# A change to a kernel

A Trainium2 kernel in Tile. Each change is traced through the code before it is run; then its result is given, and at the end why.

## The inputs

From the reference program:

~~~python
D_MODEL = 1024
BATCH = 1
SEQ = 2048
DEPTH = 1
D_MIX = D_MODEL
RWKV_WIDTH = D_MIX // 2
RWKV_HEAD_DIM = 64
RWKV_HEADS = RWKV_WIDTH // RWKV_HEAD_DIM
DECAY_LORA = 64
ICLR_LORA = 64
GATE_LORA = 128
GLA_V_WIDTH = D_MIX - RWKV_WIDTH
GLA_HEADS = 4
GLA_DV = GLA_V_WIDTH // GLA_HEADS
GLA_DK = GLA_DV // 2
GLA_K_WIDTH = GLA_HEADS * GLA_DK
GLA_GATE_LORA = 16
GLA_TAU = 16.0
GLA_CHUNK = 16
N_GROUPS = 4
EXPERTS_PER_GROUP = 8
N_EXPERTS = N_GROUPS * EXPERTS_PER_GROUP
TOP_K = 2
D_EXPERT = 512
MOE_BLOCK = 128
RMS_EPS = 1e-6
RWKV_GN_EPS = 64e-5
RWKV_SPLITS = (RWKV_WIDTH, RWKV_WIDTH, RWKV_WIDTH, DECAY_LORA, DECAY_LORA, ICLR_LORA, ICLR_LORA, GATE_LORA)
GLA_SPLITS = (GLA_K_WIDTH, GLA_K_WIDTH, GLA_V_WIDTH, GLA_GATE_LORA, GLA_GATE_LORA, GLA_V_WIDTH)
RWKV_COLS = sum(RWKV_SPLITS)
D_IN_PROJ = RWKV_COLS + sum(GLA_SPLITS)
kernel_name = 'bidir_hybrid_rwkv7_gla_hmoe'
~~~

The reference program's inputs, by name, type and shape:

~~~text
x: float32 [1, 2048, 1024]
ln1_w: float32 [1, 1024]
w_in: float32 [1, 1024, 3488]
rw_mu: float32 [1, 1920]
rw_w0_f: float32 [1, 512]
rw_w2_f: float32 [1, 64, 512]
rw_w0_b: float32 [1, 512]
rw_w2_b: float32 [1, 64, 512]
rw_a0_f: float32 [1, 512]
rw_a2_f: float32 [1, 64, 512]
rw_a0_b: float32 [1, 512]
rw_a2_b: float32 [1, 64, 512]
rw_g2: float32 [1, 128, 512]
rw_k_k: float32 [1, 512]
rw_k_a: float32 [1, 512]
rw_r_k: float32 [1, 8, 64]
rw_ln_w: float32 [1, 512]
rw_ln_b: float32 [1, 512]
gla_gw2_f: float32 [1, 16, 256]
gla_gb_f: float32 [1, 256]
gla_gw2_b: float32 [1, 16, 256]
gla_gb_b: float32 [1, 256]
gla_norm_w: float32 [1, 512]
w_out: float32 [1, 1024, 1024]
ln2_w: float32 [1, 1024]
moe_w_coarse: float32 [1, 1024, 4]
moe_b_coarse: float32 [1, 4]
moe_w_fine: float32 [1, 1024, 32]
moe_b_fine: float32 [1, 32]
moe_w_gate: float32 [1, 32, 1024, 512]
moe_w_up: float32 [1, 32, 1024, 512]
moe_w_down: float32 [1, 32, 512, 1024]
ln_f_w: float32 [1024]
~~~

## The kernel

This version passes the check below. Parts that the changes do not touch are left out, as marked.

~~~python
import math
from contextlib import ExitStack, nullcontext
import concourse.bass as bass
import concourse.tile as tile
from concourse import mybir
from concourse._compat import with_exitstack
from concourse.masks import make_identity
F32 = mybir.dt.float32
F16 = mybir.dt.float16
F32R = mybir.dt.float32r
I32 = mybir.dt.int32
AF = mybir.ActivationFunctionType
ALU = mybir.AluOpType
AX = mybir.AxisListType
PSUM = bass.MemoryType.PSUM
DRAM = bass.MemoryType.DRAM
T = 2048
D = 1024
NT = T // 128
CH = 64
NCH = T // CH
NP = 4
# ... lines 23 to 29 left out
NV = sum(n for _, n in VECS)
# ... lines 31 to 36 left out
def tile_kernel(ctx, tc, I, out, dbg=None, stop=99):
    nc = tc.nc
    V, S, G, P = nc.vector, nc.scalar, nc.gpsimd, nc.tensor
    dram = ctx.enter_context(tc.tile_pool(name="dram", bufs=1, space=DRAM))
    const = ctx.enter_context(tc.tile_pool(name="const", bufs=1))
# ... lines 42 to 44 left out
    sBG = dram.tile([NT, 128, 2, NP, 128], F32, name="sBG")
    sVT = dram.tile([NT, 128, 512], F32, name="sVT")
    sY = dram.tile([NT, 128, NP, 128], F32, name="sY")
    sW = dram.tile([NP, 2, 2, 64, 1024], F32, name="sW")
    sQ = dram.tile([NP, 2, 2, 64, 1024], F32, name="sQ")
    sLT = dram.tile([8, 128, 4, 256], F16, name="sLT")
    sGQ = dram.tile([NT, 128, 4, 256], F32, name="sGQ")
    sGV = dram.tile([NT, 128, 512], F32, name="sGV")
    sGL = dram.tile([64, T], F32, name="sGL")
    sGM = dram.tile([128, 4, NT, 2], F32, name="sGM")
    sOG = dram.tile([NT, 128, 4, 128], F32, name="sOG")
    sGO = dram.tile([NT, 128, 512], F32, name="sGO")
    sX2 = dram.tile([NT, 128, D], F32, name="sX2")
    sH = dram.tile([T, 2 * D], F16, name="sH")
    sT = dram.tile([2048 + 128, 32], I32, name="sT")
    sYb = dram.tile([2 * T, D], F32, name="sYb")
    idf = const.tile([128, 128], F32, name="idf")
    make_identity(nc, idf)
    bones = const.tile([128, 128], F32, name="bones")
    V.memset(bones, 0.0)
# ... lines 65 to 70 stand in the diff
    kks = const.tile([128, NP], F32, name="kks")
    hm = const.tile([128, 15], F32, name="hm")
    hw0 = const.tile([128, 2, NP], F32, name="hw0")
    ha0 = const.tile([128, 2, NP], F32, name="ha0")
    hka = const.tile([128, NP], F32, name="hka")
    oka = const.tile([128, NP], F32, name="oka")
    nwg = const.tile([128, 4], F32, name="nwg")
    VC = lambda nme, i=0: vec[:, VOFF[nme] + i:VOFF[nme] + i + 1]
    VS = lambda nme, n: vec[:, VOFF[nme]:VOFF[nme] + n]
    def rsqrt(pool, ss, scale, eps):
        v = pool.tile([128, 1], F32, name="rsv")
        y = pool.tile([128, 1], F32, name="rsy")
        u = pool.tile([128, 1], F32, name="rsu")
        V.tensor_scalar(v, ss, scale, eps, op0=ALU.mult, op1=ALU.add)
        S.activation(y, v, AF.Sqrt)
        V.reciprocal(y, y)
        V.scalar_tensor_tensor(u, y, v, y, op0=ALU.mult, op1=ALU.mult)
        V.tensor_scalar(u, u, -0.5, 1.5, op0=ALU.mult, op1=ALU.add)
        V.tensor_tensor(y, y, u, op=ALU.mult)
        return y
    pool = lambda name, bufs=1, **kw: tc.tile_pool(name=name, bufs=bufs, reuse_waits="tile", **kw)
# ... lines 92 to 95 left out
    xh = big.tile([128, 8, T], F16, name="xh")
    xl = big.tile([128, 8, T], F16, name="xl")
    def split(wh, wl, src):
        S.activation(wh, src, AF.Copy, scale=SW)
        V.scalar_tensor_tensor(wl, src, SW, wh, op0=ALU.mult, op1=ALU.subtract)
    def weights(c0, wh, wl, n=128):
        for q in range(2):
            wr = wp.tile([128, 512], F32, name="wr", bufs=3).rearrange("p (k c) -> p k c", c=128)
            nc.sync.dma_start(wr[:, :, :n], I["w_in"][0, q * 512:(q + 1) * 512, c0:c0 + n].rearrange("(k p) c -> p k c", p=128))
            split(wh[:, 4 * q:4 * q + 4, 0:n], wl[:, 4 * q:4 * q + 4, 0:n], wr[:, :, :n])
    wsh = wp.tile([128, 4, 8, 128], F16, name="wsh", bufs=1)
    wsl = wp.tile([128, 4, 8, 128], F16, name="wsl", bufs=1)
    place = iter(range(1 << 20))
    def halves(c0):
        i = next(place) % 4
        weights(c0, wsh[:, i], wsl[:, i])
        return wsh[:, i], wsl[:, i]
    def block(wt, j):
        ps = pp.tile([128, 512], F32, name="ip")
        o = slice(j * 512, (j + 1) * 512)
        for i, (w, xx) in enumerate(((wt[0], xh), (wt[0], xl), (wt[1], xh))):
# ... lines 117 to 121 left out
    def pull(gen, n=1):
        for _ in range(n):
# ... lines 124 to 130 left out
    def stream(cts, fin):
        wts = [halves(ct * 128) for ct in cts]
        old = None
        for j in range(5):
            pf, qt = [], []
            for i in range(3):
                if j < 4:
                    p = lo.tile([128, 514], F32, name=f"pf{i}", bufs=2)
                    q = pch.tile([128, 512], F32, name=f"ch{i}")
                    ps = yield from block(wts[i], j)
                    S.activation(p[:, 1:513], ps, AF.Copy, scale=IS2)
                    S.activation(q, ps, AF.Identity, scale=oms[:, cts[i]:cts[i] + 1])
                    if j == 0:
                        G.memset(p[:, 0:1], 0.0)
                    else:
                        G.tensor_copy(p[:, 0:1], old[0][i][:, 512:513])
                    pf.append(p)
                    qt.append(q)
                if j > 0:
                    po, qo = old[0][i], old[1][i]
                    if j < 4:
                        G.tensor_copy(po[:, 513:514], pf[i][:, 1:2])
                    else:
                        G.memset(po[:, 513:514], 0.0)
# ... lines 155 to 189 left out
        S.activation(z, z, AF.Tanh, scale=0.5)
        V.tensor_scalar(z, z, 0.5, 0.5, op0=ALU.mult, op1=ALU.add)
        for pi in range(NP):
            ps = pm.tile([128, 512], F32, name="ms")
# ... lines 194 to 208 left out
        nc.scalar.dma_start(l1b, bass.AP(tensor=I["ln1_w"].tensor, offset=I["ln1_w"].offset, ap=[[0, 128], [1, D]]))
# ... lines 210 to 242 left out
                pv = pm.tile([128, 512], F32, name="ms")
# ... lines 244 to 256 left out
        for _ in L0:
# ... lines 258 to 264 left out
        pz = pm.tile([128, 512], F32, name="ms")
# ... lines 266 to 272 left out
        V.tensor_scalar(L, L, 0.5, 0.5, op0=ALU.mult, op1=ALU.add)
        V.tensor_tensor_scan(L, rmask, L, 0.0, op0=ALU.mult, op1=ALU.add)
# ... lines 275 to 324 left out
        pt = pm.tile([128, 4, 128], F32, name="ms")
# ... lines 326 to 330 left out
    def inverse(d, pi, go):
# ... lines 332 to 364 left out
        src = (go, qq[0])
        yield
        yield
        for i in range(2):
            yield
            ps = pm.tile([128, 16, 32], F32, name="ms")
# ... lines 371 to 376 left out
            src = (z, qq[1])
# ... lines 378 to 389 left out
            ps = pm.tile([128, 512], F32, name="ms")
# ... lines 391 to 397 left out
            ps = pm.tile([128, 512], F32, name="ms")
# ... lines 399 to 433 left out
        for pi in range(NP):
# ... lines 435 to 459 left out
        G.tensor_tensor(kf, kf, kb, op=ALU.add)
        V.scalar_tensor_tensor(kf, kf, VC("rw_r_k", pi), r[:, o], op0=ALU.mult, op1=ALU.mult)
        pb = pm.tile([128, 512], F32, name="ms")
# ... lines 463 to 467 left out
    for u, (pi, bi, d) in enumerate(units):
        if bi == 0 and d == 0:
            gos.append([sa.tile([128, 16, 32], F32, name=f"go{z}") for z in range(2)])
# ... lines 471 to 502 left out
    def decays(j, pd):
# ... lines 504 to 512 left out
            pz = pd.tile([128, 512], F32, name="ms")
# ... lines 514 to 517 left out
        S.activation(A_, A_, AF.Exp, scale=-1.0)
        yield
        S.activation(A_, A_, AF.Ln, bias=1.0)
        yield
        for i, (tl, d) in enumerate(un):
# ... lines 523 to 526 left out
            if d == 0:
                V.tensor_copy(gmx[:, i, :, 1], a3[:, :, 127])
                src = a3
            else:
                V.tensor_scalar(gmx[:, i, :, 1], a3[:, :, 127], -1.0, None, op0=ALU.mult)
                G.tensor_tensor(b, b, a, op=ALU.subtract)
                src = b3
            V.tensor_copy(gmx[:, i, :, 0], src[:, :, 63])
            V.tensor_tensor(b3, src, gmx[:, i, :, 0:1].to_broadcast([128, 4, 128]), op=ALU.subtract)
# ... lines 536 to 538 left out
        for i in range(4):
            S.activation(A_[:, i], B_[:, i], AF.Exp, scale=1.0 / 16)
            S.activation(B_[:, i], B_[:, i], AF.Exp, scale=-1.0 / 16)
            yield
    nxt = decays(0, pm)
    for _ in A:
        pull(nxt)
    for _ in nxt:
# ... lines 547 to 551 left out
    wcol = const.tile([128, NT, 2], F32, name="wcol")
    ovl = const.tile([1, 3, 64], I32, name="ovl")
    bcast = lambda a, n: bass.AP(tensor=a.tensor, offset=a.offset, ap=[[0, 128], [1, n]])
# ... lines 555 to 561 left out
    ps2 = pp2.enter_context(pool("ps2", 2, space=PSUM))
# ... lines 563 to 570 left out
    cur = {}
    def vload(s):
        res = []
        for d in range(2):
# ... lines 575 to 578 left out
            res.append(z)
        return res
    cur["uv"] = vload(0)
    for d in range(2):
        G.memset(cur["uv"][d][BR[d]], 0.0)
    def chain(s):
        last, second = s == NCH - 1, s >= NCH // 2
        ar, bt, uv = [], [], cur["uv"]
        tb = cl.tile([128, 8, 128], F32, name="tb")
        for d in range(2):
# ... lines 589 to 593 left out
            ar.append(z)
            eng.dma_start(tb[BR[d]], sG[d][c, BR[d]])
            if not last:
                z = cl.tile([128, 8, 64], F32, name=f"bt{d}")
                eng.dma_start(z, sBT[d][c].rearrange("p q (h k) -> p (q h) k", h=2))
                bt.append(z)
        if not last:
            cur["uv"] = vload(s + 1)
        if s % 2 == 0:
            cur["y"] = cq.tile([128, 2, NP, 128], F32, name="yt")
            if second:
                cur["l"] = cy.tile([128, 2, NP, 128], F32, name="yl")
                for d in range(2):
                    nc.scalar.dma_start(cur["l"][:, d], sY[chunk(d, s) // 2])
        yt = cur["y"]
        col = lambda d: slice(64 * (chunk(d, s) % 2), 64 * (chunk(d, s) % 2) + 64)
        bank = lambda n="xu": [ps2.tile([128, 4, 64], F32, name=n) for _ in range(2)]
        HD = [(hf, d) for hf in range(2) for d in range(2)]
        px = bank()
        for i in range(4):
            for hf, d in HD:
# ... lines 615 to 621 stand in the diff
        def yhalf(st):
            for q in range(NP):
                for d in range(2):
                    for hh in range(2):
                        h, o = 2 * q + hh, py[d][64 * hh:64 * hh + 64, q, :]
                        if st == 0:
                            with tc.issue_after(first[d, hh]) if (d, hh) in first else nullcontext():
                                m = P.matmul(o, uv[d][:, h, :], ar[d][:, h, 64:128], start=(d, hh) not in first, stop=False,
                                             skip_group_check=True)
                            first.setdefault((d, hh), m.ins)
# ... lines 632 to 634 left out
        if not last:
            for d in range(2):
                G.tensor_tensor(cur["uv"][d][BR[d]], uv[d][BR[d]], fd[BR[d], :, fcol(d, s)].unsqueeze(2).to_broadcast([64, 8, 64]), op=ALU.mult)
        yield
        pu = bank()
        for i in range(4):
            for hf, d in HD:
                h = 4 * hf + i
                P.matmul(pu[hf][BR[d], i, :], tb[BR[d], h, 0:64], xs[BR[d], h, :], start=True, stop=True)
        for hf in range(2):
            S.activation(uv[0][BR[0], 4 * hf:4 * hf + 4, :], pu[hf][BR[0]], AF.Copy)
            V.tensor_copy(uv[1][BR[1], 4 * hf:4 * hf + 4, :], pu[hf][BR[1]])
        yield
        if not last:
# ... lines 649 to 653 left out
            for hf, d in HD:
                o = cur["uv"][d][BR[d], 4 * hf:4 * hf + 4, :]
# ... lines 656 to 658 left out
        for d in range(2):
            o = yt[:, d, :, col(d)]
            if second:
                V.tensor_tensor(o, py[d], cur["l"][:, d, :, col(d)], op=ALU.add)
            else:
                S.activation(o, py[d], AF.Copy)
# ... lines 665 to 668 left out
    def post(s, yt):
# ... lines 670 to 675 left out
            pm = ps2.tile([128, 512], F32, name="ms")
# ... lines 677 to 680 left out
            pv = ps2.tile([128, 512], F32, name="ms")
# ... lines 682 to 686 left out
        S.activation(sq, sq, AF.Exp, scale=-0.5)
        yield
        V.tensor_tensor(y2, y2, sq, op=ALU.mult)
        for pi in range(NP):
            V.tensor_scalar(yt[:, :, pi, :], yt[:, :, pi, :], VC("rw_ln_w", pi), VC("rw_ln_b", pi), op0=ALU.mult, op1=ALU.add)
        yield
        for d in range(2):
            G.tensor_tensor(y2[:, d], y2[:, d], bg[:, d, 1], op=ALU.add)
            V.tensor_tensor(y2[:, d], y2[:, d], bg[:, d, 0], op=ALU.mult)
            todo.append((chunk(d, s) // 2, yt[:, d]))
# ... lines 697 to 700 left out
    def gla_in():
# ... lines 702 to 712 left out
            vs = wp.tile([128, 512], F32, name="wr", bufs=3)
# ... lines 714 to 722 left out
        wts = [halves(1920 + 256 * ai + 128 * tl) for tl, ai in cols]
# ... lines 724 to 728 left out
                    qs = wp.tile([128, 512], F32, name="wr", bufs=3)
# ... lines 730 to 737 left out
        for j in range(4):
            nxt = decays(j + 1, ps2) if j < 3 else iter(())
# ... lines 740 to 758 left out
        V.tensor_tensor(gf[f, lo_], gmid[f, hi_], gmid[f, lo_], op=ALU.subtract)
        V.tensor_tensor(gf[f, lo_], gf[f, lo_], gend[f, lo_], op=ALU.add)
        V.tensor_tensor(gf[b, hi_], gmid[b, lo_], gmid[b, hi_], op=ALU.subtract)
        V.tensor_tensor(gf[b, hi_], gf[b, hi_], gend[b, lo_], op=ALU.subtract)
        S.activation(gf, gf, AF.Exp, scale=1.0 / 16)
# ... lines 764 to 769 left out
            pk = ps2.tile([128, 4, 128], F32, name="ms")
# ... lines 771 to 779 left out
            pu = ps2.tile([128, 4, 128], F32, name="ms")
# ... lines 781 to 794 left out
                vl = wp.tile([128, 512], F32, name="wr", bufs=3)
# ... lines 796 to 801 left out
        for t in range(VH, NT - 1):
# ... lines 803 to 805 left out
    def gla_out():
        gw = pgl.enter_context(pool("gw", 2, side="right"))
        gps = pgl.enter_context(pool("gps", 2, space=PSUM, side="right"))
        ones = gw.tile([128, 128], F32, name="ones", bufs=1)
        V.memset(ones, 1.0)
        mF = gw.tile([128, 128], F32, name="mF", bufs=1)
        mB = gw.tile([128, 128], F32, name="mB", bufs=1)
        G.affine_select(out=mF, in_=ones, pattern=[[1, 128]], compare_op=ALU.is_ge, fill=0.0, base=0, channel_multiplier=-1)
        G.affine_select(out=mB, in_=ones, pattern=[[-1, 128]], compare_op=ALU.is_ge, fill=0.0, base=0, channel_multiplier=1)
        St, gf = gla["St"], gla["gf"]
        gl2 = {}
        def load(c):
            qk = gw.tile([128, 4, 256], F32, name="qk", bufs=3)
            nc.sync.dma_start(qk, sGQ[c])
            vt = gw.tile([128, 4, 128], F32, name="vf", bufs=3)
            nc.scalar.dma_start(vt, sGV[c].rearrange("p (h v) -> p h v", v=128))
            gl2[c] = qk, vt
        def scores(c):
            if c < NT - 1:
                V.tensor_tensor(St[b, c], St[b, c], St[b, c + 1], op=ALU.add)
                V.tensor_tensor(St[b, c], St[b, c], gf[b, c + 1].unsqueeze(2).to_broadcast([64, 4, 128]), op=ALU.mult)
            qk, vt = gl2.pop(c)
# ... lines 828 to 835 left out
            ab = gw.tile([128, 4, 128], F32, name="w1", bufs=1)
            V.tensor_tensor(at, pf, mF[:, None, :].to_broadcast([128, 4, 128]), op=ALU.mult)
            V.tensor_tensor(ab, pb, mB[:, None, :].to_broadcast([128, 4, 128]), op=ALU.mult)
            V.tensor_tensor(at, at, ab, op=ALU.add)
            gl2[c] = qk, vt, at
        def mixed(c):
            qk, vt, at = gl2.pop(c)
            if c % 2 == 1:
                gl2["o"] = gw.tile([128, 2, 512], F32, name="o2")
            po = ps2.tile([128, 4, 128], F32, name="ms")
# ... lines 846 to 851 left out
            S.activation(gl2["o"][:, c % 2], po2, AF.Copy)
            gl2[c] = gl2["o"], sq
        def normed(c):
            o2, sq = gl2.pop(c)
            if c % 2 == 1:
                gl2["r"] = gw.tile([128, 2, 512], F32, name="r2", bufs=1)
            r2 = gl2["r"]
            pv = ps2.tile([128, 512], F32, name="ms")
            P.matmul(pv, ones, sq, start=True, stop=True)
            V.tensor_scalar(r2[:, c % 2], pv, 1.0 / 128, 1e-6, op0=ALU.mult, op1=ALU.add)
            if c % 2 == 0:
                S.activation(r2, r2, AF.Ln)
                S.activation(r2, r2, AF.Exp, scale=-0.5)
                for q in range(2):
                    og = gw.tile([128, 512], F32, name="w3")
                    nc.sync.dma_start(og, sOG[c + q].rearrange("p h t -> p (h t)"))
                    V.tensor_tensor(o2[:, q], o2[:, q], r2[:, q], op=ALU.mult)
                    V.tensor_tensor(o2[:, q], o2[:, q], og, op=ALU.mult)
                nc.scalar.dma_start(sGO[c:c + 2].rearrange("c p x -> p c x"), o2)
        load(NT - 1)
        for j in range(NT + 2):
            if j < NT:
                scores(NT - 1 - j)
                yield
            if 0 < j <= NT:
                mixed(NT - j)
                yield
            if j > 1:
                normed(NT + 1 - j)
                yield
# ... lines 882 to 894 stand in the diff
            pxs.close()
            q1 = p4.enter_context(pool("q1", side="right"))
            woh = q1.tile([128, 8, D], F16, name="woh")
            wol = q1.tile([128, 8, D], F16, name="wol")
            emp = q1.tile([128, 32], I32, name="emp")
            G.memset(emp, 4 * T)
            nc.sync.dma_start(sT.rearrange("(p a) e -> p a e", p=128), emp[:, None, :].to_broadcast([128, NSLOT // 128, 32]))
            def out_weights():
                for k in range(8):
                    wr = q1.tile([128, D], F32, name="wor", bufs=2)
# ... lines 905 to 907 left out
            wrt = q1.tile([128, 8, 36], F32, name="wrt")
            nc.scalar.dma_start(wrt[:, :, 0:4], I["moe_w_coarse"][0].rearrange("(k p) c -> p k c", p=128))
            nc.scalar.dma_start(wrt[:, :, 4:36], I["moe_w_fine"][0].rearrange("(k p) c -> p k c", p=128))
            for k in range(8):
                V.tensor_scalar(wrt[:, k, :], wrt[:, k, :], VC("ln2_w", k), None, op0=ALU.mult)
            brt = q1.tile([128, 36], F32, name="brt")
            nc.scalar.dma_start(brt[:, 0:4], bcast(I["moe_b_coarse"], 4))
            nc.scalar.dma_start(brt[:, 4:36], bcast(I["moe_b_fine"], 32))
            l2b = q1.tile([128, D], F32, name="l2b")
# ... lines 917 to 924 stand in the diff
            G.affine_select(out=trih, in_=oneh, pattern=[[1, 128]], compare_op=ALU.is_ge, fill=0.0, base=-1, channel_multiplier=-1)
            V.memset(cnt, 0.0)
            F.append(gla_out())
            W.append(out_weights())
    while F or W:
        pull_all(F)
        pull_all(W)
    pgl.close()
    pgb.close()
    cx = p3.enter_context(pool("cx"))
    qs = p4.enter_context(pool("qs", 2, space=PSUM, side="right"))
    q2 = p4.enter_context(pool("q2", 2, side="right"))
    qr = p4.enter_context(pool("qr", 2, side="right"))
    sTf = sT.rearrange("s (e o) -> (s e) o", o=1)
    scat = []
    WT = 10
    GRP = (4, 4, 4, 2, 2)
    GR4 = max(GRP)
    ends = [sum(GRP[:i + 1]) for i in range(len(GRP))]
    if stop <= 2:
        nc.sync.dma_start(dbg["sMX"], sGO.rearrange("c p (h t) -> c p h t", h=4))
# ... lines 946 to 971 stand in the diff
            V.tensor_tensor(fs4[:, j], f[:, j].rearrange("p (g e) -> p e g", e=8),
                            og[:, j][:, None, :].to_broadcast([128, 8, 4]), op=ALU.mult)
        fs = qr.tile([128, GR4, 8], F32, name="fs")[:, 0:g]
# ... lines 975 to 1026 stand in the diff
            return ps2.tile([128, 512], F32, name="ms")[:, 0:n]
        return ps2.tile([128, 4, 64], F32, name=("xu", "yo")[next(spl) % 2]).rearrange("p a b -> p (a b)")[:, 0:n]
    order = []
    def outproj(t, yr):
        pos = len(order)
        order.append(t)
        gx = q2.tile([128, 4, 128], F32, name="gx", bufs=3)
        nc.sync.dma_start(gx, sGO[t].rearrange("p (h t) -> p h t", t=128))
        xt = q2.tile([128, D], F32, name="xo", bufs=3)
        nc.scalar.dma_start(xt, I["x"][0, t * 128:(t + 1) * 128, :])
        mh = q2.tile([128, 8, 128], F16, name="mh", bufs=3)
        ml = q2.tile([128, 8, 128], F16, name="ml", bufs=3)
        for z, o in ((gx, slice(4, 8)), (yr, slice(0, 4))):
            S.activation(mh[:, o], z, AF.Copy, scale=LSC)
            V.scalar_tensor_tensor(ml[:, o], z, LSC, mh[:, o], op0=ALU.mult, op1=ALU.subtract)
        ks = list(range(4, 8)) + list(range(4))
        for n in range(2):
            ps = qs.tile([128, 512], F32, name="po")
            for i, (a, w) in enumerate(((mh, woh), (ml, woh), (mh, wol))):
                for j, k in enumerate(ks):
# ... lines 1047 to 1049 left out
        cur["st"].append(nc.sync.dma_start(sX2[t], xt).ins)
        hT = q2.tile([128, 8, 128], F32, name="hT", bufs=HTB)
        for hf in range(2):
            pt = ps2.tile([128, 4, 128], F32, name="ms")
            for k in range(4):
                P.transpose(pt[:, k, :], xt[:, (hf * 4 + k) * 128:(hf * 4 + k + 1) * 128], idf)
            S.activation(hT[:, hf * 4:hf * 4 + 4, :], pt, AF.Copy)
        h2 = q2.tile([128, D], F32, name="h2")
        ss = q2.tile([128, 1], F32, name="ss")
        S.activation(h2, xt, AF.Square, accum_out=ss)
        rs = rsqrt(q2, ss, 1.0 / D, 1e-6)
        yield
        pl_ = small(36)
        for k in range(8):
            P.matmul(pl_, hT[:, k, :], wrt[:, k, :], start=(k == 0), stop=(k == 7))
        gi = next(i for i, z in enumerate(ends) if pos < z)
        t0 = ends[gi] - GRP[gi]
        if pos == t0:
            cur["lg"] = qr.tile([128, GR4, 36], F32, name="lg")
        V.scalar_tensor_tensor(cur["lg"][:, pos - t0, :], pl_, rs, brt, op0=ALU.mult, op1=ALU.add)
        if pos == ends[gi] - 1:
            routes.append(route(t0, cur["lg"][:, 0:GRP[gi]], GRP[gi]))
        V.scalar_tensor_tensor(h2, xt, rs, l2b, op0=ALU.mult, op1=ALU.mult)
        hh = q2.tile([128, 2, D], F16, name="hh")
        S.activation(hh[:, 0], h2, AF.Copy, scale=SW)
        V.scalar_tensor_tensor(hh[:, 1], h2, SW, hh[:, 0], op0=ALU.mult, op1=ALU.subtract)
        nc.sync.dma_start(sH[t * 128:(t + 1) * 128, :], hh.rearrange("p a d -> p (a d)"))
    def tiles():
        while len(order) < NT:
            if todo:
                yield from outproj(*todo.pop(0))
            yield
    cur["st"] = []
    todo, posts, routes, B = [], [post(NCH // 2 + 1, cur["y"])], [], tiles()
    for s in range(NCH // 2 + 2, NCH):
        cur["s"] = s
        for _ in chain(s):
            pull(B)
            pull_all(posts)
            pull_all(routes)
        if s % 2:
            posts.append(post(s, cur["y"]))
    cur["s"], cur["st"] = NCH, []
    while posts:
        pull_all(posts)
    p3.close()
    p5, p6 = ExitStack(), ExitStack()
    m1_ = p5.enter_context(pool("m1"))
    mp = {"wq": p6.enter_context(pool("wq", 4)), "wsp": [p6.enter_context(pool("wsp", 6))] * 6}
    wpl = iter(range(1 << 20))
    def weights_of(e, res, dyn=False):
        for i, (nme, kt) in enumerate((("moe_w_gate", 4), ("moe_w_up", 4), ("moe_w_down", 2))):
            src = I[nme][0, e] if not dyn else I[nme][0, bass.ds(e, 1)].rearrange("o k f -> (o k) f")
            for c in range(2):
                wr = mp["wq"].tile([128, 2048], F32, name="wr")
                nc.sync.dma_start(wr.rearrange("p (k f) -> p k f", k=kt),
                                  src[c * kt * 128:(c + 1) * kt * 128, :].rearrange("(k p) f -> p k f", p=128))
                whl = mp["wsp"][next(wpl) % len(mp["wsp"])].tile([128, 2, 2048], F16, name="whl")
                wh, wl = whl[:, 0], whl[:, 1]
                for q in range(2):
                    o = slice(1024 * q, 1024 * q + 1024)
                    split(wh[:, o], wl[:, o], wr[:, o])
                    yield
                res.append(tuple(z.rearrange("p (k f) -> p k f", k=kt) for z in (wh, wl)))
    wts = []
    W = weights_of(0, wts)
    while not pull(B):
        pull_all(routes)
        if len(order) >= WT and cur["st"]:
            with tc.issue_after(cur["st"].pop()):
# ... lines 1120 to 1125 stand in the diff
    p4.close()
    if stop <= 4:
        nc.sync.dma_start(dbg["sX2"], sX2)
        nc.sync.dma_start(dbg["sT"], sT)
        nc.sync.dma_start(dbg["wcol"], wcol)
        return
    ASC = 16.0
    if True:
        mw = p5.enter_context(pool("mw", 2, side="right"))
        ms = p5.enter_context(pool("ms", 2, space=PSUM))
# ... lines 1136 to 1157 stand in the diff
        ysc = []
        def scatter(dst, ix, src, bound):
            ins = G.indirect_dma_start(out=dst, out_offset=bass.IndirectOffsetOnAxis(ap=ix, axis=0), in_=src, in_offset=None,
                                       bounds_check=bound, oob_is_err=False)
            for o in ysc:
                tc.declare_no_dep(ins.ins, o.ins, reason="rows of different places")
            ysc.append(ins)
        def gather(tk, tk2=None):
            xg = mw.tile([128, 2 * D], F16, name="xg")
            G.indirect_dma_start(out=xg, out_offset=None, in_=sH[:, :], in_offset=bass.IndirectOffsetOnAxis(ap=tk, axis=0))
            if tk2 is None:
                return xg, None
            x2 = mw.tile([32, 2 * D], F16, name="xg2")
            G.indirect_dma_start(out=x2, out_offset=None, in_=sH[:, :], in_offset=bass.IndirectOffsetOnAxis(ap=tk2, axis=0))
            return xg, x2
        def expert(wts, xs, sc, sc2=None):
            xg, x2 = xs
            nt = 128 if x2 is None else 160
            hT = mw.tile([128, 2, 8, 160], F16, name="hTm")
            for a in range(2):
                for kq in range(2):
                    pt = ms.tile([128, 4, 160], F16, name="tr")
# ... lines 1180 to 1185 left out
                    ins = S.activation(o, pt[:, :, 0:nt], AF.Copy) if a == 0 else V.tensor_copy(o, pt[:, :, 0:nt])
                last["AV"[a]] = ins.ins
                yield
            ah = mw.tile([128, 4, 160], F16, name="ah")
            al = mw.tile([128, 4, 160], F16, name="al")
            for m in range(4):
                pg = ms.tile([128, 2, 160], F32, name="gu")
                for i in range(2):
                    j = 0
                    for a, hf in ((0, 0), (0, 1), (1, 0)):
                        for k in range(8):
                            P.matmul(pg[:, i, 0:nt], wts[2 * i + k // 4][a][:, k % 4, m * 128:(m + 1) * 128], hT[:, hf, k, 0:nt],
# ... lines 1198 to 1200 left out
                S.activation(sg[:, 0:nt], pg[:, 0, 0:nt], AF.Silu, scale=IS2)
                V.scalar_tensor_tensor(sg[:, 0:nt], pg[:, 1, 0:nt], IS2 * ASC, sg[:, 0:nt], op0=ALU.mult, op1=ALU.mult)
                last["A"] = S.activation(ah[:, m, 0:nt], sg[:, 0:nt], AF.Copy).ins
                last["V"] = V.tensor_tensor(al[:, m, 0:nt], sg[:, 0:nt], ah[:, m, 0:nt], op=ALU.subtract).ins
# ... lines 1205 to 1207 left out
            for n in range(2):
                pd = ms.tile([128, 512], F32, name="dn")
                j = 0
                for a, b in ((ah, 0), (al, 0), (ah, 1)):
                    for m in range(4):
                        P.matmul(pd, a[:, m, 0:128], wts[4 + m // 2][b][:, m % 2, n * 512:(n + 1) * 512], start=(j == 0), stop=(j == 11))
                        j += 1
                if n == 0:
                    last["A"] = S.activation(ym[:, 0:512], pd, AF.Copy, scale=dn).ins
                else:
                    last["V"] = V.tensor_scalar(ym[:, 512:1024], pd, dn, None, op0=ALU.mult).ins
                yield
            scatter(sYb[:, :], sc, ym, 2 * T - 1)
            if x2 is not None:
                pd = ms.tile([128, 256], F32, name="dr", bufs=1)
                j = 0
                for a, b in ((ah, 0), (al, 0), (ah, 1)):
                    for m in range(4):
                        for n in range(4):
                            P.matmul(pd[32 * n:32 * n + 32, :], a[:, m, 128:160], wts[4 + m // 2][b][:, m % 2, n * 256:(n + 1) * 256],
# ... lines 1228 to 1230 left out
                S.activation(yr, pd, AF.Copy, scale=dn)
                scatter(sY4, sc2, yr, 8 * T - 1)
            yield
        def overflow():
            nbk = m1_.tile([128, 32], F32, name="nbk")
            V.memset(nbk, 0.0)
            for j in range((T - CAP + 127) // 128):
                V.scalar_tensor_tensor(nbk, cnt, float(CAP + 128 * j), nbk, op0=ALU.is_gt, op1=ALU.add)
            on32 = m1_.tile([128, 32], F32, name="on32")
            V.memset(on32, 1.0)
            pend = m1_.tile([128, 32], F32, name="pend")
            V.tensor_tensor_scan(pend, on32, nbk, 0.0, op0=ALU.mult, op1=ALU.add)
            iob = m1_.tile([128, 64], F32, name="iob")
            G.iota(iob, pattern=[[1, 64]], base=0, channel_multiplier=0, allow_small_or_imprecise_dtypes=True)
            le = mp["wq"].tile([128, 2048], F32, name="wr")[0:1].rearrange("p (a b) -> p a b", b=32)
            V.tensor_tensor(le, pend[0:1, None, :].to_broadcast([1, 64, 32]), iob[0:1, :].unsqueeze(2).to_broadcast([1, 64, 32]),
                            op=ALU.is_le)
            ov = m1_.tile([1, 3, 64], F32, name="ov")
            V.tensor_reduce(ov[:, 0, :], le, axis=AX.X, op=ALU.add)
            V.tensor_scalar(ov[:, 0, :], ov[:, 0, :], 31.0, None, op0=ALU.min)
            V.tensor_tensor(le, le, nbk[0:1, None, :].to_broadcast([1, 64, 32]), op=ALU.mult)
            V.tensor_reduce(ov[:, 1, :], le, axis=AX.X, op=ALU.add)
            V.tensor_tensor(ov[:, 1, :], iob[0:1, :], ov[:, 1, :], op=ALU.subtract)
            V.tensor_scalar(ov[:, 1, :], ov[:, 1, :], 128.0, float(CAP), op0=ALU.mult, op1=ALU.add)
            V.tensor_scalar(ov[:, 1, :], ov[:, 1, :], float(NSLOT - 128), None, op0=ALU.min)
            V.tensor_copy(ov[:, 2, :], pend[0:1, 31:32].to_broadcast([1, 64]))
# ... lines 1257 to 1269 stand in the diff
            wts = nxt
            if e == 3:
                overflow()
        p6.close()
        fx = p5.enter_context(pool("fx"))
        xr = []
        lfb = fx.tile([128, D], F32, name="lfb")
        nc.sync.dma_start(lfb, bcast(I["ln_f_w"], D))
        for t in range(0, NT, 2):
            xr.append(fx.tile([128, 2, D], F32, name=f"xr{t}"))
            load = nc.sync.dma_start(xr[-1], sX2[t:t + 2].rearrange("t p d -> p t d"))
        with ExitStack() as p7:
            mp["wq"] = p7.enter_context(pool("wqo", 2))
            mp["wsp"] = [p7.enter_context(pool("wspo", 6))]
            with tc.issue_after(load.ins):
                nbr = nc.values_load(ovl[0:1, 2, 0:1], min_val=0, max_val=63)
            with tc.For_i(0, nbr, 1) as iv:
                er = nc.values_load(ovl[0:1, 0, bass.ds(iv, 1)], min_val=0, max_val=31)
                br = nc.values_load(ovl[0:1, 1, bass.ds(iv, 1)], min_val=0, max_val=NSLOT - 128)
                ido = mw.tile([128, 1], I32, name="ido")
                nc.sync.dma_start(ido, sT[bass.ds(br, 128), bass.ds(er, 1)])
                tko = mw.tile([128, 1], I32, name="tko")
                tokens(tko, ido)
                wts = []
                for _ in weights_of(er, wts, True):
                    pass
                for _ in expert(wts, gather(tko), ido):
                    pass
        f2 = p5.enter_context(pool("f2", 3))
        def summed(t):
            yt = f2.tile([128, 2, D], F32, name="yf", bufs=6)
            nc.sync.dma_start(yt, sYk[:, t * 128:(t + 1) * 128, :].rearrange("k p d -> p k d"))
            xt = xr[t // 2][:, t % 2, :]
            V.scalar_tensor_tensor(xt, yt[:, 0], wcol[:, order.index(t), 0:1], xt, op0=ALU.mult, op1=ALU.add)
            V.scalar_tensor_tensor(xt, yt[:, 1], wcol[:, order.index(t), 1:2], xt, op0=ALU.mult, op1=ALU.add)
# ... lines 1305 to 1312 left out
        for t in range(NT):
# ... lines 1314 to 1317 left out
        finish(NT - 1, *old)
# ... lines 1319 to 1323 left out
_OUTS = [((1, T, D), 'float32')]
def kernel(**inputs):
# ... lines 1326 to 1337 left out
    for i, (shape, dtype) in enumerate(_OUTS):
        dt = _mybir.dt.from_np(_np.dtype(dtype))
        outs.append(nc.dram_tensor(f"out_{i}_dram", shape, dt, kind="ExternalOutput").ap())
# ... lines 1341 to 1344 left out
~~~

## The check

Each version is built for the chip and then run in the instruction-level simulator with its race detector on. The run must end, and the outputs must be finite and agree with the reference within bounds. A version can fail by a data race, a semaphore race, a deadlock, NaN or inf, wrong values, a read of memory that it has not written, or a refusal by the build. The simulator fills memory that was never written with NaN and refuses most reads of bytes that still belong to an earlier tile. Tile gives a tile its slot at its first write; tiles of one tag take their slots in the order in which the code first writes them, while other ready work may be reordered; a deadlock over slots is found when the kernel is built.

## Change 1, to the kernel above

~~~diff
--- before.py
+++ after.py
@@ -65,6 +65,8 @@
     V.memset(bones[0:64, 0:64], 1.0)
     V.memset(bones[64:128, 64:128], 1.0)
     cnt = const.tile([128, 32], F32, name="cnt")
+    lst = const.tile([128, 2, 32], F32, name="lst")
+    idt = const.tile([128, NT, 2], I32, name="idt")
     fdec = const.tile([128, 2, NP, NCH + 1], F32, name="fdec")
     vec = const.tile([128, NV], F32, name="vec")
     oms = const.tile([128, 15], F32, name="oms")
@@ -615,7 +617,7 @@
                 h = 4 * hf + i
                 P.matmul(px[hf][BR[d], i, :], ar[d][:, h, 0:64], uv[d][:, h, :], start=True, stop=True)
         xs = cw.tile([128, 8, 64], F32, name="xs")
-        S.activation(xs[:, 0:4], px[0], AF.Copy)
+        cur["m"] = S.activation(xs[:, 0:4], px[0], AF.Copy).ins
         V.tensor_copy(xs[:, 4:8], px[1])
         py = bank("yo")
         first = {}
@@ -882,13 +884,15 @@
     def pull_all(gens):
         while gens and pull(gens[0]):
             gens.pop(0)
-    FP = (3, 1)
+    FP, WP = (3, 1), (0, 1, 2, 3)
     F, W = [gla_in()], []
     for s in range(NCH // 2 + 2):
-        for _ in chain(s):
+        for i, _ in enumerate(chain(s)):
             for _ in range(FP["gla" in cur]):
                 pull_all(F)
-            pull_all(W)
+            if W and i in WP:
+                with tc.issue_after(cur["m"]):
+                    pull_all(W)
             if F or "gla" in cur:
                 continue
             cur["gla"] = 1
@@ -917,8 +921,20 @@
             nc.scalar.dma_start(l2b, bcast(I["ln2_w"], D))
             io32 = q1.tile([128, 32], F32, name="io32")
             G.iota(io32, pattern=[[1, 32]], base=0, channel_multiplier=0, allow_small_or_imprecise_dtypes=True)
-            idt = q1.tile([128, NT, 2], I32, name="idt")
             G.iota(idt, pattern=[[128, NT], [T, 2]], base=0, channel_multiplier=1)
+            idh_ = q1.tile([128, 2, NT], F16, name="idh_")
+            for k in range(2):
+                for o in range(2):
+                    G.iota(idh_[:, k, o::2], pattern=[[128 - 256 * o, NT // 2]], base=T * k + 128 * (NT // 2 - o), channel_multiplier=0,
+                           allow_small_or_imprecise_dtypes=True)
+            pcol = q1.tile([128, 256], F16, name="pcol")
+            G.iota(pcol[:, 0:128], pattern=[[1, 128]], base=0, channel_multiplier=0, allow_small_or_imprecise_dtypes=True)
+            G.iota(pcol[:, 128:256], pattern=[[0, 4], [1, 32]], base=128, channel_multiplier=0, allow_small_or_imprecise_dtypes=True)
+            prow = q1.tile([128, 2], F32, name="prow")
+            G.iota(prow[:, 0:1], pattern=[[0, 1]], base=0, channel_multiplier=1, allow_small_or_imprecise_dtypes=True)
+            for n in range(4):
+                G.iota(prow[32 * n:32 * n + 32, 1:2], pattern=[[0, 1]], base=128, channel_multiplier=1, allow_small_or_imprecise_dtypes=True)
+            V.memset(lst, 0.0)
             oneh = q1.tile([128, 128], F16, name="oneh")
             V.memset(oneh, 1.0)
             trih = q1.tile([128, 128], F16, name="trih")
@@ -946,26 +962,21 @@
         p3.close()
         pp2.close()
         return
-    def first_max(src, mx, io, n, w, g):
+    def first_max(src, mx, io, n, w, g, ix):
         eq = qr.tile([128, GR4, 8], F32, name="eq")[:, 0:g, 0:n]
         V.tensor_tensor(eq, src, mx.unsqueeze(2).to_broadcast([128, g, n]), op=ALU.is_lt)
         V.scalar_tensor_tensor(eq, eq, 64.0, io[:, None, 0:n].to_broadcast([128, g, n]), op0=ALU.mult, op1=ALU.add)
-        ix = qr.tile([128, GR4], F32, name=f"ix{w}")[:, 0:g]
         V.tensor_reduce(ix, eq, axis=AX.X, op=ALU.min)
         oh = qr.tile([128, GR4, 8], F32, name=f"oh{w}")[:, 0:g, 0:n]
         V.tensor_tensor(oh, io[:, None, 0:n].to_broadcast([128, g, n]), ix.unsqueeze(2).to_broadcast([128, g, n]), op=ALU.is_equal)
-        return oh, ix
+        return oh
     def route(t0, lg, g):
         bc = lambda z, n: z.unsqueeze(2).to_broadcast([128, g, n])
         c, f = lg[:, :, 0:4], lg[:, :, 4:36]
         cm = qr.tile([128, GR4], F32, name="cm")[:, 0:g]
         V.tensor_reduce(cm, c, axis=AX.X, op=ALU.max)
-        ec = qr.tile([128, GR4, 4], F32, name="ec")[:, 0:g]
-        V.tensor_tensor(ec, c, bc(cm, 4), op=ALU.subtract)
-        S.activation(ec, ec, AF.Exp)
-        pg = qr.tile([128, GR4], F32, name="pg")[:, 0:g]
-        V.tensor_reduce(pg, ec, axis=AX.X, op=ALU.add)
-        og, gi = first_max(c, cm, io32, 4, 0, g)
+        gi = qr.tile([128, GR4], F32, name="gi")[:, 0:g]
+        og = first_max(c, cm, io32, 4, 0, g, gi)
         yield
         fs4 = qr.tile([128, GR4, 8, 4], F32, name="fs4")[:, 0:g]
         for j in range(g):
@@ -975,52 +986,72 @@
         V.tensor_reduce(fs, fs4, axis=AX.X, op=ALU.add)
         m1 = qr.tile([128, GR4], F32, name="m1")[:, 0:g]
         m2 = qr.tile([128, GR4], F32, name="m2")[:, 0:g]
+        ix = qr.tile([128, 2, GR4], F32, name="ix")[:, :, 0:g]
         V.tensor_reduce(m1, fs, axis=AX.X, op=ALU.max)
-        o1, i1 = first_max(fs, m1, io32, 8, 1, g)
+        o1 = first_max(fs, m1, io32, 8, 1, g, ix[:, 0])
         V.scalar_tensor_tensor(fs, o1, -3.0e38, fs, op0=ALU.mult, op1=ALU.add)
         V.tensor_reduce(m2, fs, axis=AX.X, op=ALU.max)
-        o2, i2 = first_max(fs, m2, io32, 8, 2, g)
-        yield
+        first_max(fs, m2, io32, 8, 2, g, ix[:, 1])
+        yield
+        V.scalar_tensor_tensor(ix, gi[:, None, :].to_broadcast([128, 2, g]), 8.0, ix, op0=ALU.mult, op1=ALU.add)
+        oh = qr.tile([128, 2, GR4, 32], F16, name="OH")[:, :, 0:g]
+        V.tensor_tensor(oh, io32[:, None, None, :].to_broadcast([128, 2, g, 32]), ix.unsqueeze(3).to_broadcast([128, 2, g, 32]),
+                        op=ALU.is_equal)
+        ob = qr.tile([128, GR4, 32], F16, name="ob")[:, 0:g]
+        V.tensor_tensor(ob, oh[:, 0], oh[:, 1], op=ALU.add)
+        pp_ = small((g + 1) * 32).rearrange("p (g e) -> p g e", e=32)
+        for j in range(g + 1):
+            for i in range(min(j + 1, g)):
+                P.matmul(pp_[:, j], trih if i == j else oneh, ob[:, i], start=(i == 0), stop=(i == min(j, g - 1)))
+        rh = qr.tile([128, 2, GR4, 2, 32], F16, name="rh")[:, :, 0:g]
+        V.tensor_tensor(rh[:, :, :, 0, :], oh, idh_[:, :, t0:t0 + g].unsqueeze(3).to_broadcast([128, 2, g, 32]), op=ALU.mult)
+        V.tensor_scalar(rh[:, :, :, 1, :], oh, prow[:, 0:1], None, op0=ALU.mult)
+        ps_ = qr.tile([128, GR4, 32], F32, name="pos")[:, 0:g]
+        V.tensor_tensor(ps_, pp_[:, 0:g], cnt[:, None, :].to_broadcast([128, g, 32]), op=ALU.add)
+        V.tensor_tensor(cnt, cnt, pp_[:, g], op=ALU.add)
+        yield
+        tp = qr.tile([128, 2, GR4, 32], F32, name="tp", bufs=1)[:, :, 0:g]
+        V.tensor_tensor(tp, oh, ps_[:, None].to_broadcast([128, 2, g, 32]), op=ALU.mult)
+        px = qr.tile([128, 2, GR4], F32, name="px")[:, :, 0:g]
+        V.tensor_reduce(px, tp, axis=AX.X, op=ALU.add)
+        pq = small(128).rearrange("p (a b) -> p a b", a=2)
+        qs_ = []
+        for k in range(2):
+            for j in range(g):
+                q = qr.tile([128, 256], F16, name="q", bufs=GR4)
+                V.tensor_scalar(q, pcol, px[:, k, j:j + 1], None, op0=ALU.is_equal)
+                qs_.append((q, rh[:, k, j].rearrange("p a b -> p (a b)")))
+        for a in range(2):
+            for i, (q, z) in enumerate(qs_):
+                P.matmul(pq[:, a], q[:, 128 * a:128 * a + 128], z, start=(i == 0), stop=(i == len(qs_) - 1))
+        for i in range(2):
+            V.tensor_tensor(lst, lst, pq[:, :, 32 * i:32 * i + 32], op=ALU.add)
+        yield
+        V.scalar_tensor_tensor(px, px, 32.0, ix, op0=ALU.mult, op1=ALU.add)
+        pi_ = (m1_ if t0 + g == NT else qr).tile([128, 2, GR4], I32, name="pi")[:, :, 0:g]
+        V.tensor_copy(pi_, px)
+        places.extend((pi_[:, k, j:j + 1], order[t0 + j], k) for k in range(2) for j in range(g))
+        ec = qr.tile([128, GR4, 4], F32, name="ec")[:, 0:g]
+        V.tensor_tensor(ec, c, bc(cm, 4), op=ALU.subtract)
         V.tensor_tensor(m2, m2, m1, op=ALU.subtract)
+        S.activation(ec, ec, AF.Exp)
         S.activation(m2, m2, AF.Exp)
+        pg = qr.tile([128, GR4], F32, name="pg")[:, 0:g]
+        V.tensor_reduce(pg, ec, axis=AX.X, op=ALU.add)
         V.scalar_tensor_tensor(pg, m2, 1.0, pg, op0=ALU.add, op1=ALU.mult)
         V.reciprocal(wcol[:, t0:t0 + g, 0], pg)
         V.tensor_tensor(wcol[:, t0:t0 + g, 1], wcol[:, t0:t0 + g, 0], m2, op=ALU.mult)
-        oh = []
-        for ix in (i1, i2):
-            V.scalar_tensor_tensor(ix, gi, 8.0, ix, op0=ALU.mult, op1=ALU.add)
-            o = qr.tile([128, GR4, 32], F16, name=f"OH{len(oh)}")[:, 0:g]
-            V.tensor_tensor(o, io32[:, None, :].to_broadcast([128, g, 32]), bc(ix, 32), op=ALU.is_equal)
-            oh.append(o)
-        ob = qr.tile([128, GR4, 32], F16, name="ob")[:, 0:g]
-        V.tensor_tensor(ob, oh[0], oh[1], op=ALU.add)
-        pp_ = small(2 * g * 32).rearrange("p (a g e) -> p a g e", a=2, g=g)
-        P.matmul(pp_[:, 0], trih, ob, start=True, stop=True)
-        P.matmul(pp_[:, 1], oneh, ob, start=True, stop=True)
-        ps_ = qr.tile([128, GR4, 32], F32, name="pos")[:, 0:g]
-        for j in range(g):
-            V.tensor_tensor(ps_[:, j], pp_[:, 0, j], cnt, op=ALU.add)
-            V.tensor_tensor(cnt, cnt, pp_[:, 1, j], op=ALU.add)
-        yield
-        places = []
-        for k, ix in enumerate((i1, i2)):
-            tp = qr.tile([128, GR4, 32], F32, name="tp")[:, 0:g]
-            V.tensor_tensor(tp, ps_, oh[k], op=ALU.mult)
-            px = qr.tile([128, GR4], F32, name="px")[:, 0:g]
-            V.tensor_reduce(px, tp, axis=AX.X, op=ALU.add)
-            V.scalar_tensor_tensor(px, px, 32.0, ix, op0=ALU.mult, op1=ALU.add)
-            pi_ = qr.tile([128, GR4], I32, name=f"pi{k}")[:, 0:g]
-            V.tensor_copy(pi_, px)
-            places.append(pi_)
-        yield
-        for k, pi_ in enumerate(places):
-            for j in range(g):
-                ins = G.indirect_dma_start(out=sTf, out_offset=bass.IndirectOffsetOnAxis(ap=pi_[:, j:j + 1], axis=0),
-                                           in_=idt[:, order[t0 + j], k:k + 1], in_offset=None)
-                for o in scat:
-                    tc.declare_no_dep(ins.ins, o.ins, reason="places of different tokens")
-                scat.append(ins)
-                yield
+        yield
+        while places and t0 + g < NT:
+            place()
+            yield
+    places = []
+    def place():
+        pi_, t, k = places.pop(0)
+        ins = G.indirect_dma_start(out=sTf, out_offset=bass.IndirectOffsetOnAxis(ap=pi_, axis=0), in_=idt[:, t, k:k + 1], in_offset=None)
+        for o in scat:
+            tc.declare_no_dep(ins.ins, o.ins, reason="places of different tokens")
+        scat.append(ins)
     spl = iter(range(1 << 20))
     def small(n):
         if cur["s"] < NCH:
@@ -1120,6 +1151,14 @@
                 pull(W, 2)
     while routes:
         pull_all(routes)
+    assert order == [NT // 2 + i // 2 if i % 2 == 0 else NT // 2 - 1 - i // 2 for i in range(NT)]
+    em = m1_.tile([128, 2, 32], F32, name="em")
+    for a in range(2):
+        V.tensor_scalar(em[:, a], cnt, prow[:, a:a + 1], 4.0 * T, op0=ALU.is_le, op1=ALU.mult)
+    ids = m1_.tile([128, 2, 32], I32, name="ids")
+    V.tensor_tensor(ids, lst, em, op=ALU.add)
+    tks = m1_.tile([128, 2, 32], I32, name="tks")
+    V.tensor_scalar(tks, ids, T - 1, None, op0=ALU.bitwise_and)
     for _ in W:
         pass
     pp2.close()
@@ -1136,22 +1175,13 @@
         mp["wsp"] += [p6.enter_context(pool("wsp2", 8))] * 8
         idh = m1_.tile([128, 128], F16, name="idh")
         V.tensor_copy(idh, idf)
-        idm = m1_.tile([128, 32], I32, name="idm")
-        nc.sync.dma_start(idm, sT[0:128, :])
-        idr = m1_.tile([128, 32], I32, name="idr")
-        for n in range(4):
-            nc.sync.dma_start(idr[32 * n:32 * n + 32, :], sT[128:160, :])
-        tkm = m1_.tile([128, 32], I32, name="tkm")
-        tkr = m1_.tile([32, 32], I32, name="tkr")
         def tokens(dst, src):
             V.tensor_scalar(dst, src, T - 1, None, op0=ALU.bitwise_and)
-        tokens(tkm, idm)
-        tokens(tkr, idr[0:32, :])
         qtr = m1_.tile([128, 1], I32, name="qtr")
         for n in range(4):
             G.memset(qtr[32 * n:32 * n + 32, :], n)
         idq = m1_.tile([128, 32], I32, name="idq")
-        V.tensor_scalar(idq, idr, 4, None, op0=ALU.mult)
+        V.tensor_scalar(idq, ids[:, 1], 4, None, op0=ALU.mult)
         V.tensor_tensor(idq, idq, qtr.to_broadcast([128, 32]), op=ALU.add)
         sYk = sYb.rearrange("(k t) d -> k t d", k=2)
         sY4 = sYb.rearrange("r (q c) -> (r q) c", q=4)
@@ -1257,13 +1287,15 @@
             V.tensor_copy(ovl, ov)
         last = {}
         PL = (0, 1, 2, 2, 2, 2, 1, 1, 2)
-        xs = gather(tkm[:, 0:1], tkr[:, 0:1])
+        xs = gather(tks[:, 0, 0:1], tks[0:32, 1, 0:1])
+        while places:
+            place()
         for e in range(32):
             nxt, W = [], iter(())
             xe = xs
             if e < 31:
-                xs, W = gather(tkm[:, e + 1:e + 2], tkr[:, e + 1:e + 2]), weights_of(e + 1, nxt)
-            for i, _ in enumerate(expert(wts, xe, idm[:, e:e + 1], idq[:, e:e + 1])):
+                xs, W = gather(tks[:, 0, e + 1:e + 2], tks[0:32, 1, e + 1:e + 2]), weights_of(e + 1, nxt)
+            for i, _ in enumerate(expert(wts, xe, ids[:, 0, e:e + 1], idq[:, e:e + 1])):
                 if i > 0:
                     with tc.issue_after(last["A"]), tc.issue_after(last["V"]):
                         pull(W, PL[i])
~~~

### Trace

1. Hunks in order.
   - Const pool: `lst` [128,2,32] F32 (256 B) and `idt` [128,16,2] I32 (128 B, moved from q1).
   - `chain`: `cur["m"]` records the Copy into `xs[:, 0:4]`.
   - Driver loop: `WP`; W is pulled under `issue_after(cur["m"])` on trips 0 to 3.
   - q1: new `idh_`, `pcol` (F16), `prow` (F32), and the memset of `lst`.
   - `first_max`: the caller supplies `ix`.
   - `route`: tags `gi`, `ix`, `OH`, `rh`, `tp`, `px`, `q` (bufs=GR4), `pi`; PSUM `pp_` of (g+1)*32 and `pq` of 128 columns; list `places`; `place()`.
   - After the routes: `em`, `ids`, `tks` in m1.
   - Expert set-up: the sT reads `idm`, `idr` and the tokens `tkm`, `tkr` go; `idq` reads `ids[:, 1]`.
   - Expert loop: gather and scatter use `tks` and `ids`; leftover places are issued after the first gather.

2. `cur["m"]`. Can it be unset when `issue_after(cur["m"])` runs? The pull happens inside the body of `for i, _ in enumerate(chain(s))`. The Copy stands after the px matmuls and before the printed yields. Whether an unprinted line yields before it cannot be seen, and the verdict does not need it. The edge reaches only instructions on ScalarE, the Copy's engine, so it delays weight work without pointing backwards.

3. Iota constants. `idh_[:, k, o::2]`: for o=0 the base is 2048k+1024 with step 128, so tiles 8,9,...,15. For o=1 the base is 2048k+896 with step -128, so tiles 7,...,0. The assert on `order` gives 8,7,9,6,..., which agrees. The values are multiples of 128 up to 3968, exact in F16. `pcol` holds 0..127 and then 128..159 four times; `prow` column 1 holds 128..159 on each quarter. All of these are iotas by GPSIMD into SBUF, and each quarter starts at a multiple of 32. They close.

4. Prefix counts. With g=4, j=0 uses only `trih` on `ob[:,0]`. j=2 uses `oneh` on 0 and 1, then `trih` on 2. j=4 uses `oneh` on all four, start at i=0 and stop at i=3. `pp_` takes 160 columns and `small` offers 256 or more. Each region's group finishes, in code order, before the next start. `ps_` adds the old `cnt`, then `cnt` takes `pp_[:, g]`. The arithmetic is right, and `ob` has as many slots as simultaneous uses require here.

5. `lst` and its readers. `V.memset(lst, 0.0)` comes before the routes exist. A token with rank px lands on row px of `pq[:,0]`, or on the four copies of row 128..159 in `pq[:,1]`. Its value is tile base plus partition, both added from columns 0:32 and 32:64. `em` adds 8192 where cnt <= row. An empty row therefore has id 8192, outside the scatter bound 4095, and token 8192 & 2047 = 0, inside sH. `ids` and `tks` live in m1, while `prow` is used before `p4.close()`. The data layout closes.

6. The tag `q`, run by hand for the first group, g=4 (`GRP = (4, 4, 4, 2, 2)`, so GR4=4). The loop
   `q = qr.tile([128, 256], F16, name="q", bufs=GR4)` / `V.tensor_scalar(q, pcol, px[:, k, j:j + 1], ...)`
   runs for k=0,1 and j=0..3, hence eight tiles q0..q7 on four slots. All eight stay in `qs_`. Is a slot released before the fifth write needs it?

7. The readers are
   `for a in range(2): for i, (q, z) in enumerate(qs_): P.matmul(pq[:, a], q[:, 128 * a:128 * a + 128], z, start=(i == 0), ...)`.
   q0 is read by (a=0,i=0) and again by (a=1,i=0). Its release depends on both. In code order (a=1,i=0) follows (a=0,i=7), which reads q7. q0..q3 fill the four slots. q4's write waits for q0's slot, that is for (a=1,i=0). If that matmul keeps its place, it waits for (a=0,i=4) through (a=0,i=7), and (a=0,i=4) needs q4. That is a closed cycle: q4 -> release of q0 -> (a=1,i=0) -> (a=0,i=4) -> q4.

8. Can (a=1,i=0) be moved ahead of (a=0,i=4)? Both write `pq`, a 128-column F32 view of one PSUM tile and so one 2 KiB bank. The columns are disjoint, 0:64 and 64:128. Same-bank accesses inside a tile are tracked by bank, and two TensorE instructions there get queue order, which needs no semaphore but keeps the sequence. Under that rule the move is not available and the scheduler has nothing left to release a slot.

9. The other reading, tested as well: `yhalf` puts `tc.issue_after(first[d, hh])` on matmuls of one bank, which would be redundant if such order were always kept. Suppose the scheduler does run (a=1,i=0..3) early. The Trainium skill's PSUM page states that a `first_mm` matmul clears the written bits of the whole bank over the quadrants it writes. (a=1,i=0) has start=True in the bank of the open group a=0. So (a=0,i=4) would find its bits clear and overwrite the sums of q0..q3. On a chip the k=0 entries of the list would vanish and the output would be wrong. This way out is no pass either.

10. Do the smaller groups escape? With g=2 there are four q tiles on four slots, which fit. The g=4 groups come first, at positions 0..3, 4..7 and 8..11, so the escape does not matter.

11. Remaining tags. `px` and `rh` are allocated once per route, with two slots. `tp` has bufs=1; its reader `V.tensor_reduce(px, tp...)` is in the same step, so it frees at once. `pi_` in qr is consumed by `while places and t0 + g < NT: place()` in the same generator. The last group's `pi_` is in m1, because its places are issued after `p4.close()`. `declare_no_dep` among scatters covers only writes to distinct places. These give no earlier fault.

12. Removed reads. `idm` and `idr` read sT after its scatters. The only printed sT reader left after them besides the debug copy is the overflow path, `nc.sync.dma_start(ido, sT[...])`, a tracked access to the same DRAM tile. `idq` takes int32 `ids[:, 1]` times 4, an operation the old line also had, with a value of at most 32768 for an empty row. No fault here.

13. Weighing. The fault met first is the slot cycle on `q` in the first four-tile route: eight live tiles on four slots, with the second reader of q0 behind the last reader of q7. It does not depend on data or timing and should be found while the kernel is built. The alternative in step 9 is no pass either and ranks second, since it needs the matmuls of one bank to change order. The forecast is a deadlock over slots.

Verdict before the run: it deadlocks (chance of passing: 4 in 100).

### Result

The version deadlocked.

~~~text
DeadlockException: Deadlock detected!
Tile q_16181 (needed by I-16182, InstTensorScalarPtr from kernel.py::1022) is waiting for a slot of tag 'q' (without tag= or offset=, a tile's tag is its name) of pool 'qr' (bufs=4); all of that tag's slots are held by q_16173, q_16175, q_16177, q_16179.
Tile xo_17898 (needed by I-17899, InstDMACopy from kernel.py::1067) is waiting for a slot of tag 'xo' (without tag= or offset=, a tile's tag is its name) of pool 'q2' (bufs=3); all of that tag's slots are held by xo_17450, xo_17560, xo_17679.
Tile ms_17518 (needed by I-17519, InstMatmult from kernel.py::1086) is waiting for a slot of tag 'ms' (without tag= or offset=, a tile's tag is its name) of pool 'ps2' (bufs=2); all of that tag's slots are held by ms_16172, ms_17512.
Tile hT_17511 (needed by I-17517, InstActivation from kernel.py::1087) is waiting for a slot of tag 'hT' (without tag= or offset=, a tile's tag is its name) of pool 'q2' (bufs=1); all of that tag's slots are held by hT_17401.
Tile rsy_17638 (needed by I-17641, InstActivation from kernel.py::87) is waiting for a slot of tag 'rsy' (without tag= or offset=, a tile's tag is its name) of pool 'q2' (bufs=2); all of that tag's slots are held by rsy_17418, rsy_17528.
Tile wr_18746 (needed by I-18747, InstDMACopy from kernel.py::1136) is waiting for a slot of tag 'wr' (without tag= or offset=, a tile's tag is its name) of pool 'wq' (bufs=4); all of that tag's slots are held by wr_18500, wr_18563, wr_18624, wr_18685.
Tile po_18030 (needed by I-18031, InstMatmult from kernel.py::1078) is waiting for a slot of tag 'po' (without tag= or offset=, a tile's tag is its name) of pool 'qs' (bufs=2); all of that tag's slots are held by po_17906, po_17941.
If the tiles on a line above must be live at the same time, raise bufs= for their tag or give some of them another tag.
  line 1373, in kernel: with _tile.TileContext(nc, schedule_with_timeline_sim=True) as tc:
~~~

## Trying a fix

Steps 6 and 7 found this fault: q_16181, the fifth of eight tiles, lacks a slot because q_16173 to q_16179 await their `a=1` readers. Each half of `pcol` gets its own `q`, immediately consumed; eight 256-column slots would enlarge `qr`.

~~~diff
--- before.py
+++ after.py
@@ -1016,13 +1016,10 @@
         V.tensor_reduce(px, tp, axis=AX.X, op=ALU.add)
         pq = small(128).rearrange("p (a b) -> p a b", a=2)
-        qs_ = []
-        for k in range(2):
-            for j in range(g):
-                q = qr.tile([128, 256], F16, name="q", bufs=GR4)
-                V.tensor_scalar(q, pcol, px[:, k, j:j + 1], None, op0=ALU.is_equal)
-                qs_.append((q, rh[:, k, j].rearrange("p a b -> p (a b)")))
         for a in range(2):
-            for i, (q, z) in enumerate(qs_):
-                P.matmul(pq[:, a], q[:, 128 * a:128 * a + 128], z, start=(i == 0), stop=(i == len(qs_) - 1))
+            for i in range(2 * g):
+                k, j = divmod(i, g)
+                q = qr.tile([128, 128], F16, name="q", bufs=GR4)
+                V.tensor_scalar(q, pcol[:, 128 * a:128 * a + 128], px[:, k, j:j + 1], None, op0=ALU.is_equal)
+                P.matmul(pq[:, a], q, rh[:, k, j].rearrange("p a b -> p (a b)"), start=(i == 0), stop=(i == 2 * g - 1))
         for i in range(2):
             V.tensor_tensor(lst, lst, pq[:, :, 32 * i:32 * i + 32], op=ALU.add)
~~~

Each `q` is now read by the matmul right behind its write, so four slots serve all sixteen writes of a four-tile group. Group `a=0` still ends before `a=1` starts, so its sums in the shared bank stand. The four slots shrink from 2048 to 1024 bytes per partition. The price is eight more Vector instructions per such group. A race or a second deadlock hidden by the first remains the main risk. Chance of passing: 85 in 100.

The patched version passed the check.

The run confirms that one reader per `q`, placed right behind its write, removes the deadlock; the patched version was not run on a chip. The patch cures the fault and keeps the on-chip list the change set out to build. It gives up the single 256-column compare per tile, which becomes two of 128. Another place to mend is `bufs=GR4`: `2 * GR4` would hold all eight tiles, at 2048 bytes more per partition than in change 1, but no run tested whether they fit.

## Why change 1 failed

A slot passes on only after its tile's last reader, and Tile first writes tiles of one tag in code order. The matmuls into the one `pq` tile keep queue order, so a second pass over the tiles cannot begin before the first pass ends. Before the change `route` had no `q`. The two lists it kept, `oh` and `places`, held tiles with a tag each (`OH0`, `OH1`, `pi0`, `pi1`), and each `tp` was read by the `V.tensor_reduce` right after its write, so its slot came free before it was needed again.

On a chip. The build stops while the instructions are being ordered, so no program exists and nothing reaches a chip.

The trace in hindsight. The forecast was right. Steps 6 and 7 decided it. Step 8's claim that the matmuls of one bank keep their queue order is borne out by the stop: with the `a=1` readers free to run early, the first slots would have been released. Step 9's wrong values were not run. The patched version still puts both accumulations in one bank, but in queue order `a=0` ends before `a=1` starts, so the second `start` clears no open group. Step 2 left one order to unprinted lines, and the verdict did not rest on it. Step 13 misnames one matmul: the second reader of q0 stands behind the first reader of q7, (a=0,i=7), as step 7 has it; the last reader of q7 is (a=1,i=7).

To carry over. When a loop fills tiles of one tag and a later loop reads them all in several passes, count the tiles alive before the first tile's last reader and compare that with bufs; if matmuls are then interleaved to shorten lifetimes, check that no `start` of one group clears the written bits of another group still open in the same PSUM bank and quadrants.
